# A change to a kernel

A Trainium2 kernel in raw Bass. Each change is traced through the code before it is run; then its result is given, and at the end why.

## The inputs

From the reference program:

~~~python
D_MODEL = 1024
BATCH = 1
SEQ = 1024
DEPTH = 2
GRID_W = 64
D_ATTN = D_MODEL // 2
D_HGRN = D_MODEL // 4
D_CONV = D_MODEL - D_ATTN - D_HGRN
HEAD_DIM = 64
N_HEADS = D_ATTN // HEAD_DIM
N_KV_HEADS = 2
KV_GROUP = N_HEADS // N_KV_HEADS
ROPE_THETA = 10000.0
Q_BLOCK = 128
HGRN_HEAD_DIM = 64
HGRN_HEADS = D_HGRN // HGRN_HEAD_DIM
HGRN_CHUNK = 64
F_MIN = 1e-6
CONV_WIDTH = 31
CONV_PAD = (CONV_WIDTH - 1) // 2
D_FF = ((8 * D_MODEL // 3 + 255) // 256) * 256
EPS = 1e-6
LN_EPS = 1e-5
SPLITS = (D_ATTN, N_KV_HEADS * HEAD_DIM, N_KV_HEADS * HEAD_DIM,
          D_HGRN, D_HGRN, D_HGRN, D_HGRN, D_HGRN, D_CONV, D_CONV)
D_IN_PROJ = int(sum(SPLITS))
SPLIT_IDX = tuple(int(c) for c in np.cumsum(SPLITS)[:-1])
kernel_name = "hybrid_attn_hgrn2_conformer_encoder"
_drawn_inputs = setup_inputs
def setup_inputs(seed: int = 0) -> dict:
    key = jax.random.key(seed)
    ks = jax.random.split(key, 24)
    f32 = jnp.float32
    def gain(k, shape):
        return 1.0 + 0.02 * jax.random.normal(k, shape, f32)
    def bias(k, shape):
        return 0.02 * jax.random.normal(k, shape, f32)
    def dense(k, shape, fan_in):
        return jax.random.normal(k, shape, f32) * fan_in ** -0.5
    return {
        "x": jax.random.normal(ks[0], (BATCH, SEQ, D_MODEL), f32),
        "mix_norm_w": gain(ks[1], (DEPTH, D_MODEL)),
        "w_in": dense(ks[2], (DEPTH, D_MODEL, D_IN_PROJ), D_MODEL),
        "q_norm_w": gain(ks[3], (DEPTH, HEAD_DIM)),
        "k_norm_w": gain(ks[4], (DEPTH, HEAD_DIM)),
        "hgrn_lb_logits": 0.5 * jax.random.normal(ks[5], (DEPTH, 2, D_HGRN), f32),
        "hgrn_gnorm_w": gain(ks[6], (DEPTH, HGRN_HEAD_DIM)),
        "conv_dw_w": dense(ks[7], (DEPTH, CONV_WIDTH, D_CONV), CONV_WIDTH),
        "conv_dw_b": bias(ks[8], (DEPTH, D_CONV)),
        "conv_ln_w": gain(ks[9], (DEPTH, D_CONV)),
        "conv_ln_b": bias(ks[10], (DEPTH, D_CONV)),
        "conv_pw_w": dense(ks[11], (DEPTH, D_CONV, D_CONV), D_CONV),
        "conv_pw_b": bias(ks[12], (DEPTH, D_CONV)),
        "attn_out_norm_w": gain(ks[13], (DEPTH, D_ATTN)),
        "conv_out_norm_w": gain(ks[14], (DEPTH, D_CONV)),
        "w_out": dense(ks[15], (DEPTH, D_MODEL, D_MODEL), D_MODEL),
        "ffn_norm_w": gain(ks[16], (DEPTH, D_MODEL)),
        "w_gate": dense(ks[17], (DEPTH, D_MODEL, D_FF), D_MODEL),
        "w_up": dense(ks[18], (DEPTH, D_MODEL, D_FF), D_MODEL),
        "w_down": dense(ks[19], (DEPTH, D_FF, D_MODEL), D_FF),
    }
def setup_inputs(seed=0):
    import zlib
    import numpy as np
    out = dict(_drawn_inputs(seed))
    spreads = {}
    factors = {'q_norm_w': 4.278,
     'k_norm_w': 4.7,
     'hgrn_gnorm_w': 8.0,
     'conv_ln_w': 4.287,
     'conv_ln_b': 4.122,
     'attn_out_norm_w': 3.235,
     'conv_out_norm_w': 5.447,
     'ffn_norm_w': 3.748,
     'conv_pw_b': 4.9}
    for name, (base, spread) in spreads.items():
        noise = np.random.default_rng([zlib.crc32(name.encode()), seed]).standard_normal(out[name].shape)
        drawn = base * np.exp(spread * noise) if base else spread * noise
        out[name] = __import__('jax').numpy.asarray(drawn.astype(out[name].dtype))
    for name, factor in factors.items():
        out[name] = (out[name] * factor).astype(out[name].dtype)
    return out
~~~

## The kernel

This version passes the check below. Parts that the changes do not touch are left out, as marked.

~~~python
from contextlib import ExitStack
import numpy as np
import concourse.bass as bass
from concourse import mybir
ALU = mybir.AluOpType
ACT = mybir.ActivationFunctionType
AX = mybir.AxisListType
F32 = mybir.dt.float32
F32R = mybir.dt.float32r
U8 = mybir.dt.uint8
U32 = mybir.dt.uint32
BF16 = mybir.dt.bfloat16
P = 128
DEPTH = 2
S = 1024
D = 1024
KT = D // P
HALF = 512
HD = 64
D_ATTN, D_HGRN, D_CONV = 512, 256, 256
# ... lines 21 to 25 left out
D_FF = 2816
FT = D_FF // P
EPS, LN_EPS, F_MIN = 1e-6, 1e-5, 1e-6
C = 128
NC = S // C
# ... lines 31 to 34 left out
IN_ORDER = (18, 16, 19, 17,
# ... lines 36 to 39 left out
JOB_QKV, JOB_GATE, JOB_QV, JOB_G = 4, 10, 14, 18
GROUPS = (8, 8, 6)
N_IN, N_OUT = len(IN_ORDER), D // P
JOBS = N_IN + N_OUT + sum(2 * g + N_OUT for g in GROUPS)
JOB_OUT = N_IN
JOB_FFN = JOB_OUT + N_OUT
W8_PER_LAYER = JOBS - N_OUT
VC = {}
# ... lines 48 to 54 left out
def build(nc, x_in, w8, w6, vecs, lb_in, pw_in, consts, cos_sin_in, masks_in, y):
    with ExitStack() as ctx:
        base = [16512]
        def at(name, offset, shape, dt=F32):
            return nc.alloc_sbuf_tensor_at(name, shape, dt, offset=offset)
        def sb(name, shape, dt=F32, size=4):
            off = base[0]
            n = size
            for d in shape[1:]:
                n *= d
            base[0] += (n + 31) // 32 * 32
            return at(name, off, shape, dt)
        def sem(name):
            return ctx.enter_context(nc.semaphore(name))
        X0 = base[0]
        X = sb("x_res", [P, KT, S])
        H0 = base[0]
        HH = sb("h_hi", [P, KT, S], F32R)
        HL = sb("h_lo", [P, KT, S], F32R)
        WR = sb("w_raw", [P, 2, KT, P])
        WH = sb("w_hi", [P, 2, KT, P], F32R)
        WL = sb("w_lo", [P, 2, KT, P], F32R)
        cst = sb("consts", [P, NCONST])
        vec_all = sb("vec_all", [P, DEPTH, NVEC])
        vec = sb("vec", [P, NVEC])
        pw_all = sb("pw_all", [P, DEPTH, 2 * D_CONV])
        pw = sb("pw", [P, 2, D_CONV])
        masks = sb("masks", [P, 2, 3, C], U8, 1)
        keep = sb("keep", [P, S], BF16, 2)
        lbl = sb("lb_logits", [P, DEPTH, 4])
        lb_all = sb("lb_all", [P, DEPTH, 8])
        lb = sb("lb", [P, 8])
        small = sb("small", [P, 16])
        negmax = sb("negmax", [P, 64])
# ... lines 89 to 94 stand in the diff
        AH = at("act_hi", A0, [P, 8, S], F32R)
        AL = at("act_lo", A0 + 32768, [P, 8, S], F32R)
        T0 = at("tmp0", A0 + 65792, [P, S])
        T1 = at("tmp1", A0 + 65792 + 4096, [P, S])
# ... lines 99 to 106 stand in the diff
        SF = at("gate_b", A0 + 8448, [P, 4, S])
        SN = at("gate_k", A0 + 8448 + 16384, [P, 4, S])
        QV = at("hgrn_qv", A0 + 8448 + 32768, [P, 4, S])
        G = at("hgrn_g", A0 + 8448 + 49152, [P, 2, S])
        QKV = at("qkv", X0, [P, 6, S])
        CA = at("conv_acc", X0 + 24576, [P, 2, S])
        RQ = at("rope_rs", A0, [P, S])
        RT = at("rope_t", A0 + 4096, [P, S])
        RQ2 = at("rope_sq", A0 + 8448 + 49152 + 4096, [P, S])
        CSQ = at("conv_sq", A0, [P, 2, S])
        CR = at("conv_rs", A0 + 65792, [P, S])
        off = H0
        EX, TOK, MS = [], [], []
        for b in range(4):
            EX.append(at(f"ex{b}", off, [P, SLOTS, 2, C])); off += SLOTS * 1024
            TOK.append(at(f"tok{b}", off, [P, 2, 2, C])); off += 2048
            MS.append(at(f"ms{b}", off, [P, 2, 2, C])); off += 2048
        off = H0 + 65536 - 8192
        HO = at("hgrn_o", off, [P, 2, S])
# ... lines 126 to 138 left out
        MIX = [(4 + t, HO[:, t, :]) for t in range(2)] + [(6 + t, CA[:, t, :]) for t in range(2)] + \
              [(t, QKV[:, t, :]) for t in range(4)]
        B01 = ctx.enter_context(nc.psum_tensor("b01", [P, 2, HALF], F32))
        B23 = ctx.enter_context(nc.psum_tensor("b23", [P, 2, HALF], F32))
        B45 = ctx.enter_context(nc.psum_tensor("b45", [P, 2, HALF], F32))
        B67 = ctx.enter_context(nc.psum_tensor("b67", [P, 2, HALF], F32))
        JP = (B01, B23)
        def flat(t):
            return t[:, :, :].rearrange("p a b -> p (a b)")
# ... lines 148 to 150 left out
        s_raw = [sem("w_raw_even"), sem("w_raw_odd")]
        s_whi = sem("w_hi_done")
        s_split = sem("w_split")
        s_job = sem("job_done")
        s_free = [sem("psum_even_free"), sem("psum_odd_free")]
        s_acc = sem("sumsq_ready")
# ... lines 157 to 162 stand in the diff
        s_ah = sem("act_hi_done")
        s_al = sem("act_lo_done")
        s_small = sem("small_ready")
        s_lbe = sem("lb_exp")
        s_passed = sem("waits_passed")
        s_rope = sem("cos_sin_loaded")
# ... lines 169 to 198 left out
        s_ml = sem("mix_lo")
# ... lines 200 to 210 left out
        s_ri = sem("attn_rinv")
        s_pn = sem("attn_p_pool")
        s_pm = sem("attn_p_dve")
        s_pt = sem("attn_pt")
        s_pth = sem("attn_pt_hi")
        s_ptl = sem("attn_pt_lo")
# ... lines 217 to 223 stand in the diff
                    s_oo]
        def tokens(j, b):
            n, d = 2 * j + b // 2, b % 2
            start = n * C if d == 0 else S - C - n * C
            return start, start + C - 1 if d == 0 else start
        def halves(ap, size, d, later):
# ... lines 230 to 234 left out
        def _(sp):
            sp.dma_start(X[:, :, :], x_in).then_inc(s_x, 16)
# ... lines 237 to 239 left out
            for s in counters:
                sp.sem_inc(s, 1)
            def load(src, slot, kt, job):
                sp.wait_ge(s_split, job + 1)
# ... lines 244 to 252 left out
            with sp.Fori(0, DEPTH) as l:
                stream(l, N_IN, 0, l * W8_PER_LAYER, w8)
                stream(l, 2, JOB_OUT, l * W8_PER_LAYER + JOB_OUT, w8)
                sp.wait_ge(s_ml, (l + 1) * 8 + 1)
                sp.wait_ge(s_xst, l * 128 + 16)
                sp.dma_start(X[:, :, :], y).then_inc(s_x, 16)
                stream(l, W8_PER_LAYER - JOB_OUT - 2, JOB_OUT + 2, l * W8_PER_LAYER + JOB_OUT + 2, w8)
                stream(l, N_OUT, W8_PER_LAYER, l * N_OUT, w6)
            sp.wait_ge(s_split, DEPTH * JOBS + 1)
            sp.dma_start(WR[:, 0, :, :], w8[0].rearrange("p (k c) -> p k c", k=KT)).then_inc(s_raw[0], 16)
            sp.wait_ge(s_xst, 16 + DEPTH * 128)
            sp.wait_ge(s_split, DEPTH * JOBS + 3)
        @block.gpsimd
        def _(pool):
            pool.memset(small[:, 8:9], 0.0).then_inc(s_split, 1)
            pool.memset(small[:, 9:10], 0.0).then_inc(s_split, 1)
            def split(slot, job):
                pool.wait_ge(s_whi, job + 2)
# ... lines 271 to 282 stand in the diff
                def exponents(j, b):
                    start, last = tokens(j, b)
                    d = b % 2
                    f = SF[:, 2 * d:2 * d + 2, bass.ds(start, C)]
                    blocks = f.rearrange("p t (n q) -> p t n q", q=LEAF)
                    mid = LEAF // 2 - 1 + d
                    pool.tensor_tensor(EX[b][:, K_LEAF, :, :].rearrange("p t (n q) -> p t n q", q=LEAF),
                                       blocks[:, :, :, mid:mid + 1].to_broadcast([P, 2, C // LEAF, LEAF]), blocks,
                                       ALU.subtract)
                    pool.tensor_tensor(EX[b][:, K_END, :, :],
                                       SF[:, 2 * d:2 * d + 2, bass.ds(last, 1)].to_broadcast([P, 2, C]), f,
                                       ALU.subtract).then_inc(s_pd, 1)
                def keys(j, b):
                    start, _ = tokens(j, b)
                    d, tok = b % 2, bass.ds(start, C)
                    k = SN[:, 2 * d:2 * d + 2, tok]
                    pool.wait_ge(s_he, l * STEPS + 4 * j + b + 2)
                    pool.sem_inc(s_passed, 1)
# ... lines 301 to 311 left out
                def step(j, b, ahead):
                    if b + 3 < ahead:
                        pool.wait_ge(s_ho, l * STEPS + 4 * j + b + 1)
                        pool.sem_inc(s_passed, 1)
# ... lines 316 to 318 left out
                with pool.Fori(0, STEPS // 4 - 1) as j:
# ... lines 320 to 323 left out
                for u in range(16):
                    n = u * 4
                    pool.wait_ge(s_ri, l * 64 + n + 2)
                    pool.sem_inc(s_passed, 1)
                    pool.tensor_scalar(PB[:, u % 2, 0, :], PB[:, u % 2, 0, :], rinv[:, n:n + 1], None,
                                       ALU.mult).then_inc(s_pn, 1)
# ... lines 330 to 344 stand in the diff
        @block.scalar
        def _(act):
            def round_hi(slot, job, count, done):
                act.wait_ge(s_raw[slot], count)
                act.wait_ge(s_job, done + 1)
                act.copy(WH[:, slot, :, :], WR[:, slot, :, :]).then_inc(s_whi, 1)
            round_hi(0, 0, 16, 0)
            def next_hi(par, pair, job):
                act.wait_ge(s_job, job + 1)
                if par == 0:
                    act.wait_ge(s_raw[1], (pair + 1) * 16)
                    act.copy(WH[:, 1, :, :], WR[:, 1, :, :]).then_inc(s_whi, 1)
# ... lines 357 to 364 stand in the diff
                        act.wait_ge(s_job, job + 2)
# ... lines 366 to 372 stand in the diff
            def residual_square(l, done, first, store):
                def evac(j, par, ps):
                    i = done + 2 * j + par
                    tile = X[:, bass.ds(2 * j + par, 1), :].rearrange("p o s -> p (o s)")
                    act.wait_ge(s_free[par], l * (JOBS // 2) + first // 2 + j + 2)
                    act.wait_ge(s_acc, i + 1)
                    act.activation(SQ[:, :], tile, ACT.Square).then_inc(s_sq, 1)
                    if store:
                        act.dma_start(y[:, bass.ds(2 * j + par, 1), :].rearrange("p o s -> p (o s)"),
# ... lines 382 to 384 left out
            act.dma_start(y, X[:, :, :]).then_inc(s_xst, 16)
            act.wait_ge(s_small, 2)
            for k in range(KT):
                if k > 0:
                    act.wait_ge(s_acc, k + 1)
                act.activation(SQ[:, :], X[:, k, :], ACT.Square).then_inc(s_sq, 1)
# ... lines 391 to 402 stand in the diff
                job_pairs(l, JOB_QKV, JOB_GATE - JOB_QKV, to_qkv, to_qkv)
                def rope_square(t):
                    act.wait_ge(s_rst, l * 5 + t + 1)
                    act.activation(RQ2[:, :], QKV[:, t, :], ACT.Square).then_inc(s_rsq, 1)
                def rope_root(t):
                    act.wait_ge(s_rst, l * 5 + t + 2)
                    act.wait_ge(s_rn, l * 5 + t + 1)
                    act.activation(RQ[:, :], flat(B45), ACT.Sqrt, bias=small[:, 2:3] if t < 4 else small[:, 1:2],
                                   scale=1.0 if t < 4 else 1.0 / HD).then_inc(s_rrt, 1)
                for job in range(JOB_GATE, N_IN):
                    par = job % 2
                    next_hi(par, l * (JOBS // 2) + job // 2, l * JOBS + job)
                    if job == JOB_GATE + 1:
                        act.wait_ge(s_dw, (l + 1) * 2 * CONV_WIDTH + 1)
                    if JOB_GATE < job <= JOB_GATE + 5:
                        rope_root(job - JOB_GATE - 1)
# ... lines 419 to 424 left out
                    if job == 17:
                        act.wait_ge(s_ct, l * 4 + 3)
                        act.activation(CR[:, :], flat(B45), ACT.Sqrt, bias=small[:, 3:4],
                                       scale=1.0 / D_CONV).then_inc(s_ca, 1)
                        act.wait_ge(s_gf, l + 2)
                        act.activation(SF[:, :, :], SF[:, :, :], ACT.Ln).then_inc(s_gl, 1)
                    if job == 18:
                        act.wait_ge(s_cv, l * 3 + 3)
                        for t in range(2):
                            ins = act.activation(CA[:, t, :], CA[:, t, :], ACT.Silu,
                                                 bias=vec[:, VC["lnb"] + t:VC["lnb"] + t + 1])
                        ins.then_inc(s_ca, 1)
                    if job == 19:
                        act.wait_ge(s_ct, l * 4 + 4)
                        for t, ps in ((0, B45), (1, B67)):
                            bias = vec[:, VC["pwb"] + t:VC["pwb"] + t + 1]
# ... lines 441 to 443 left out
                    act.wait_ge(s_job, l * JOBS + job + 2)
                    ps = flat(JP[par])
                    if job < JOB_QV:
                        act.activation(SF[:, job - JOB_GATE, :], ps, ACT.Sigmoid)
                        act.activation(SN[:, job - JOB_GATE, :], ps, ACT.Sigmoid, scale=-1.0).then_inc(s_free[par], 1)
                    elif job < JOB_G:
                        act.copy(QV[:, job - JOB_QV, :], ps).then_inc(s_free[par], 1)
                    else:
                        act.activation(G[:, par, :], ps, ACT.Silu).then_inc(s_free[par], 1)
                act.wait_ge(s_ct, l * 4 + 4 + 1)
                act.activation(CR[:, :], flat(B45), ACT.Sqrt, bias=small[:, 1:2],
                               scale=1.0 / D_CONV).then_inc(s_ca, 1)
                act.drain()
# ... lines 457 to 486 left out
                act.drain()
# ... lines 488 to 490 left out
                for t, ps in ((0, B45), (1, B67)):
                    act.wait_ge(s_tp, tp + 1 + t + 1)
                    act.activation(NR[:, t, :], flat(ps), ACT.Sqrt, bias=small[:, 1:2],
                                   scale=1.0 / HD).then_inc(s_ta, 1)
                act.drain()
                for g in range(N_KV):
                    act.copy(KHH[64 * g:64 * g + 64, g, :], QKV[64 * g:64 * g + 64, 4, :]).then_inc(s_kq, 1)
                act.drain()
# ... lines 499 to 507 left out
                def q_hi(u):
                    t, par, h = u // 4, (u // 2) % 2, u % 2
                    if u >= 2:
                        act.wait_ge(s_as, l * 64 + (u - 1) * 4 + 1)
                    r = slice(64 * par, 64 * par + 64)
                    act.copy(QS[r, u % 2, :], QKV[r, t, h * HALF:(h + 1) * HALF]).then_inc(s_qh, 1)
                def o_low(u):
                    act.wait_ge(s_pv, l * 128 + (u + 1) * 8 + 1)
                    if u >= 1:
                        act.wait_ge(s_oo, l * 16 + u + 1)
# ... lines 518 to 523 stand in the diff
                        if v >= 0:
                            for kt in (2 * m, 2 * m + 1):
                                n = v * 8 + kt
                                act.wait_ge(s_pt, l * 128 + n + 2)
                                if n >= 2:
                                    act.wait_ge(s_pv, l * 128 + n)
                                act.copy(PTH[:, kt % 2, :], B45[:, kt % 2, :]).then_inc(s_pth, 1)
                        if u < 16:
# ... lines 532 to 535 left out
                            act.activation(PB[:, u % 2, m, :], flat(JP[m % 2]), ACT.Exp, bias=negmax[:, n:n + 1],
# ... lines 537 to 542 left out
                act.drain()
                act.wait_ge(s_oo, l * 16 + 16 + 1)
                act.activation(SQT[:, :, :], QKV[:, 0:4, :], ACT.Square).then_inc(s_ta, 1)
                for n, (k, src) in enumerate(MIX):
                    if n == 4:
                        act.wait_ge(s_tp, tp + 4)
                        act.activation(NR[:, 0, :], flat(B45), ACT.Sqrt, bias=small[:, 1:2],
                                       scale=1.0 / D_ATTN).then_inc(s_ta, 1)
                    if n >= 4:
                        act.wait_ge(s_mf, l * 4 + n - 2)
                    elif n == 0:
                        act.wait_ge(s_tv, tv + 2)
# ... lines 555 to 575 stand in the diff
                    if gi == len(GROUPS) - 1:
                        update = residual_square(l, 16 + l * 16, first, True)
                        job_pairs(l, first, N_OUT, update, update)
                    else:
                        job_pairs(l, first, N_OUT, nothing, nothing)
                    first += N_OUT
        @block.vector
        def _(dve):
            SUB, MUL, ADD = ALU.subtract, ALU.mult, ALU.add
            def mul(out, a, b):
                return dve.tensor_tensor(out, a, b, MUL)
            dve.memset(small[:, 1:2], EPS)
            dve.memset(small[:, 2:3], EPS * HD)
            dve.memset(small[:, 3:4], LN_EPS)
            dve.memset(small[:, 4:5], 0.0)
            dve.memset(ACC[:, :], 0.0)
            dve.drain()
            dve.memset(small[:, 7:8], 0.0).then_inc(s_small, 1)
            def add_square(i):
                dve.drain()
                dve.wait_ge(s_sq, i + 2)
                dve.tensor_tensor(ACC[:, :], ACC[:, :], SQ[:, :], ADD).then_inc(s_acc, 1)
# ... lines 598 to 605 left out
            dve.drain()
            for i in range(DEPTH):
                dve.tensor_tensor(ll[:, i, :], ll[:, i, :], small[:, 12:16], SUB)
            dve.drain()
            dve.memset(keep[:, ::C], 0.0)
            dve.tensor_copy(small[:, 8:9], ll[:, 0, 0:1]).then_inc(s_small, 1)
            dve.wait_ge(s_lbe, 2)
            dve.tensor_tensor(small[:, 12:16], ll[:, 0, :], ll[:, 1, :], ADD)
            dve.drain()
            dve.reciprocal(small[:, 12:16], small[:, 12:16])
            dve.drain()
            for i in range(DEPTH):
                mul(ll[:, i, :], ll[:, i, :], small[:, 12:16])
            dve.drain()
            dve.tensor_tensor(la[:, 0, 0:4], ll[:, 0, :], ll[:, 0, :], SUB)
            dve.tensor_tensor(la[:, 1, 0:4], ll[:, 0, :], ll[:, 1, :], ADD)
            dve.drain()
            dve.tensor_tensor(la[:, 1, 0:4], la[:, 1, 0:4], ll[:, 0, :], SUB)
            dve.drain()
            for i in range(DEPTH):
                dve.tensor_scalar(la[:, i, 4:8], la[:, i, 0:4], -1.0, 1.0, MUL, ADD)
            dve.drain()
            def col(name, k=0):
# ... lines 629 to 647 stand in the diff
                        if evac:
                            dve.wait_ge(s_job, l * JOBS + first + 2 * j + par + 2)
                            evac(j, par, flat(JP[par]))
            def residual(l, done, stat):
                def evac(j, par, ps):
                    tile = X[:, bass.ds(2 * j + par, 1), :].rearrange("p o s -> p (o s)")
                    dve.tensor_tensor(tile, ps, tile, ADD).then_inc(s_free[par], 1)
# ... lines 655 to 657 left out
            with dve.Fori(0, DEPTH) as l:
                dve.wait_ge(s_job, l * JOBS + 1)
                dve.tensor_copy(vec[:, :], vec_all[:, bass.ds(l, 1), :].rearrange("p o n -> p (o n)"))
                dve.tensor_copy(pw[:, :, :].rearrange("p k n -> p (k n)"),
                                pw_all[:, bass.ds(l, 1), :].rearrange("p o n -> p (o n)"))
                dve.tensor_copy(lb[:, :], lb_all[:, bass.ds(l, 1), :].rearrange("p o n -> p (o n)"))
                dve.drain()
                norm_h(l, 0, "mix")
                dve.drain()
                dve.wait_ge(s_hh, l * 16 + 8 + 1)
                dve.sem_inc(s_passed, 1)
                for t in range(2):
                    dve.memset(U[:, t, 0:PAD], 0.0)
                    dve.memset(U[:, t, PAD + S:PAD + S + PAD], 0.0)
                def glu(j, par, ps):
                    dve.wait_ge(s_free[0], l * (JOBS // 2) + j + 2)
                    u = U[:, bass.ds(j, 1), PAD:PAD + S].rearrange("p o s -> p (o s)")
                    dve.tensor_tensor(u, ps, u, MUL).then_inc(s_free[1], 1)
                job_pairs(l, 0, JOB_QKV, None, glu)
                dve.wait_ge(s_xst, 16 + l * 128)
                dve.sem_inc(s_passed, 1)
                dve.drain()
                for w in range(CONV_WIDTH):
                    for t in range(2):
                        n = 2 * w + t
                        dve.wait_ge(s_dw, l * (2 * CONV_WIDTH) + max(n - 1, 0) + 1)
                        win, tap = U[:, t, w:w + S], col("dww", t * CONV_WIDTH + w)
                        if w == 0:
                            ins = dve.tensor_scalar(CA[:, t, :], win, tap, col("dwb", t), MUL, ADD)
# ... lines 687 to 689 left out
                def rope(t):
# ... lines 691 to 693 left out
                    dve.drain()
                    dve.scalar_tensor_tensor(src, src, col("qn" if t < 4 else "kn"), RQ[:, :], MUL, MUL).then_inc(s_rn, 1)
# ... lines 696 to 698 left out
                    dve.drain()
                    dve.tensor_tensor(src, src, RT[:, :], ADD).then_inc(s_rd, 1)
                dve.drain()
# ... lines 702 to 704 left out
                for par in range(2):
                    dve.wait_ge(s_free[par], l * (JOBS // 2) + JOB_QV // 2 + 1)
# ... lines 707 to 709 left out
                dve.drain()
# ... lines 711 to 718 left out
                dve.drain()
# ... lines 720 to 726 left out
                dve.drain()
                dve.memset(small[:, 7:8], 0.0).then_inc(s_gb, 1)
                dve.wait_ge(s_job, l * JOBS + N_IN + 1)
# ... lines 730 to 733 left out
                def exponents(j, b):
                    start, _ = tokens(j, b)
# ... lines 736 to 750 left out
                def queries(j, b):
                    start, _ = tokens(j, b)
# ... lines 753 to 765 left out
                dve.drain()
# ... lines 767 to 771 left out
                def step(j, b, ahead):
                    d, k = b % 2, l * STEPS + 4 * j + b
                    dve.wait_ge(s_rc, k + 2)
                    for n, (ps, m, part) in enumerate(((B23, 1, 0), (B23, 2, 1), (B45, 0, 0))):
# ... lines 776 to 778 left out
                        dve.sem_inc(s_passed, 1)
                        dve.copy_predicated(
                            MS[b][:, :, :, :], masks[:, d, m, :].unsqueeze(1).unsqueeze(1).to_broadcast([P, 2, 2, C]),
                            ps[:, :, 2 * part * C:2 * (part + 1) * C].rearrange("p a (t c) -> p a t c", t=2)).then_inc(s_cp, 1)
                    if b + 3 < ahead:
                        dve.wait_ge(s_ho, k + 1)
                        dve.sem_inc(s_passed, 1)
                        exponents(j + (b + 3) // 4, (b + 3) % 4)
                    tok = bass.ds(tokens(j, b)[0], C)
                    dve.drain()
                    dve.wait_ge(s_ho, k + 2)
                    dve.sem_inc(s_passed, 1)
# ... lines 791 to 806 left out
                dve.drain()
# ... lines 808 to 810 left out
                dve.drain()
                dve.scalar_tensor_tensor(HO[:, :, :], HO[:, :, :], col("hgn"), NR[:, :, :], MUL, MUL)
                dve.drain()
                mul(HO[:, :, :], HO[:, :, :], G[:, :, :]).then_inc(s_tv, 1)
                dve.drain()
                dve.wait_ge(s_kq, l * 2 + 3)
                for g in range(N_KV):
                    r = slice(64 * g, 64 * g + 64)
                    dve.tensor_tensor(KLL[r, g, :], QKV[r, 4, :], KHH[r, g, :].bitcast(F32), SUB).then_inc(s_kl2, 1)
                dve.wait_ge(s_vh, l + 2)
                dve.tensor_tensor(VST[:, :, :, 1, :], B67[:, :, :].rearrange("p a (b g e) -> p (a b) g e", g=N_KV, e=HD),
                                  VST[:, :, :, 0, :].bitcast(F32), SUB).then_inc(s_vl, 1)
                def q_lo(u):
# ... lines 824 to 826 left out
                    dve.tensor_tensor(QS[o, u % 2, :], QKV[r, t, h * HALF:(h + 1) * HALF],
                                      QS[r, u % 2, :].bitcast(F32), SUB).then_inc(s_ql2, 1)
# ... lines 829 to 833 left out
                def normalise(n):
                    dve.wait_ge(s_ex, l * 64 + n + 2)
                    dve.reciprocal(rinv[:, n:n + 1], rowsum[:, n:n + 1]).then_inc(s_ri, 1)
                    if n % 4:
                        dve.wait_ge(s_ri, l * 64 + n + 2)
                        block_n = PB[:, (n // 4) % 2, n % 4, :]
                        dve.tensor_scalar(block_n, block_n, rinv[:, n:n + 1], None, MUL).then_inc(s_pm, 1)
                q_lo(0)
                q_lo(1)
                for u in range(17):
# ... lines 844 to 846 left out
                    for m in range(4):
                        if u < 16:
                            n = u * 4 + m
                            dve.wait_ge(s_as, l * 64 + n + 2)
                            dve.tensor_reduce(negmax[:, n:n + 1], flat(JP[m % 2]), AX.X, ALU.max, negate=True).then_inc(s_mx, 1)
                        if u < 16 and m > 0:
                            normalise(4 * u + m - 1)
                        if v >= 0:
                            for kt in (2 * m, 2 * m + 1):
                                dve.wait_ge(s_pth, l * 128 + v * 8 + kt + 2)
                                dve.tensor_tensor(PTL[:, kt % 2, :], B45[:, kt % 2, :],
                                                  PTH[:, kt % 2, :].bitcast(F32), SUB).then_inc(s_ptl, 1)
# ... lines 859 to 863 left out
                dve.drain()
                def mixed_lo(n):
                    k, src = MIX[n]
                    dve.wait_ge(s_mh, l * 8 + n + 2)
                    dve.tensor_tensor(HL[:, k, :], src, HH[:, k, :].bitcast(F32), SUB).then_inc(s_ml, 1)
                for n in range(4):
                    mixed_lo(n)
                    if n == 1:
                        dve.drain()
                dve.wait_ge(s_ta, ta + 5 + 1)
                dve.reciprocal(NR[:, 0, :], NR[:, 0, :])
                dve.drain()
                for n in range(4, 8):
                    src = MIX[n][1]
                    dve.scalar_tensor_tensor(src, src, col("attn", n - 4), NR[:, 0, :], MUL, MUL).then_inc(s_mf, 1)
# ... lines 879 to 881 left out
                dve.drain()
                dve.memset(ACC[:, :], 0.0)
                dve.wait_ge(s_x, 16 * (l + 2))
                dve.sem_inc(s_passed, 1)
                update = residual(l, 8 + l * 16, True)
                job_pairs(l, JOB_OUT, N_OUT, update, update)
                dve.drain()
                norm_h(l, 1, "ffn")
                first, pairs = JOB_FFN, 0
                for gi, g in enumerate(GROUPS):
                    def product(j, par, ps):
                        n = l * FT + pairs + j
                        dve.wait_ge(s_free[0], l * (JOBS // 2) + first // 2 + j + 2)
                        dve.wait_ge(s_al, n + 1)
                        mul(T1[:, :], ps, T0[:, :]).then_inc(s_free[1], 1)
                    job_pairs(l, first, 2 * g, None, product)
                    first += 2 * g
                    pairs += g
                    stat = gi == len(GROUPS) - 1
                    if stat:
                        dve.wait_ge(s_al, l * FT + pairs + 1)
                        dve.memset(ACC[:, :], 0.0)
                    update = residual(l, 16 + l * 16, stat)
                    job_pairs(l, first, N_OUT, update, update)
                    dve.drain()
# ... lines 907 to 946 stand in the diff
                        pe.wait_ge(s_rd, l * 5 + t)
                        full(B67, rot, QKV[:, t - 1, :]).then_inc(s_rr, 1)
                    if t < 5:
                        pe.wait_ge(s_rsq, l * 5 + t + 2)
                        if t:
                            pe.wait_ge(s_rrt, l * 5 + t + 1)
                        full(B45, head_ones, RQ2[:, :]).then_inc(s_rst, 1)
                    if job == 15:
                        pe.wait_ge(s_dw, (l + 1) * 2 * CONV_WIDTH + 1)
                        pe.wait_ge(s_rrt, l * 5 + 5 + 1)
                        full(B45, ones, CA[:, 0, :], True, False)
                        full(B45, ones, CA[:, 1, :], False, True).then_inc(s_ct, 1)
                    if job == 16:
                        pe.wait_ge(s_ca, l * 5 + 2)
                        full(B45, ones, CSQ[:, 0, :], True, False)
                        full(B45, ones, CSQ[:, 1, :], False, True).then_inc(s_ct, 1)
# ... lines 963 to 968 left out
                    if job == 19:
                        pe.wait_ge(s_ca, l * 5 + 4 + 1)
                        full(B45, ones, CSQ[:, 0, :], True, False)
                        full(B45, ones, CSQ[:, 1, :], False, True).then_inc(s_ct, 1)
                for par in range(2):
                    pe.wait_ge(s_free[par], l * (JOBS // 2) + N_IN // 2 + 1)
                    pe.sem_inc(s_passed, 1)
# ... lines 976 to 983 left out
                def begin(j, b):
# ... lines 985 to 993 left out
                    scores(B01, 1, b, RECT + 1, RECT + 1).then_inc(s_sc, 1)
                pe.wait_ge(s_ca, l * 5 + 5 + 1)
                begin(0, 0)
                def step(j, b, ahead):
# ... lines 998 to 1001 left out
                    scores(B45, 0, b, K_LEAF, Q_LEAF).then_inc(s_sc, 1)
# ... lines 1003 to 1026 left out
                full(B45, head_ones, SQT[:, 0, :]).then_inc(s_tp, 1)
# ... lines 1028 to 1047 left out
                for u in range(18):
                    v = u - 1
                    for m in range(4):
# ... lines 1051 to 1061 left out
                        if 0 <= v < 16:
                            for kt in (2 * m, 2 * m + 1):
# ... lines 1064 to 1069 left out
                                for z in range(4):
                                    ins = pe.transpose(B45[:, kt % 2, z * P:(z + 1) * P],
                                                       PB[:, v % 2, z, kt * P:(kt + 1) * P], ident)
# ... lines 1073 to 1076 left out
                        if m > 0 and 0 <= v < 16:
                            pv(v, 2 * m - 2)
                            pv(v, 2 * m - 1)
                pe.wait_ge(s_ta, ta + 4 + 1)
                for t in range(4):
                    ins = full(B45, ones, SQT[:, t, :], t == 0, t == 3)
# ... lines 1083 to 1095 stand in the diff
    f = np.float32
    rows = S // GRID_W
    row = np.repeat(np.arange(rows, dtype=f), GRID_W)
    colm = np.tile(np.arange(GRID_W, dtype=f), rows)
    half = HD // 2
    inv = (f(ROPE_THETA) ** (-np.arange(0, half, 2, dtype=f) / f(half))).astype(f)
# ... lines 1102 to 1111 left out
    ones = np.ones((P, P), f)
# ... lines 1113 to 1118 left out
    for d in range(2):
        first, later = (s, t) if d == 0 else (t, s)
# ... lines 1121 to 1125 left out
def kernel(**inputs):
# ... lines 1127 to 1134 left out
    for l in range(DEPTH):
# ... lines 1136 to 1138 left out
        for g in GROUPS:
            pair = np.stack([gate[t0:t0 + g], up[t0:t0 + g]], axis=1).reshape(2 * g, P, KT * P)
# ... lines 1141 to 1171 left out
~~~

## The check

Each version is built for the chip and then run in the instruction-level simulator with its race detector on. The run must end, and the outputs must be finite and agree with the reference within bounds. A version can fail by a data race, a semaphore race, a deadlock, NaN or inf, wrong values, a read of memory that it has not written, or a refusal by the build. The simulator fills memory that was never written with NaN and refuses most reads of bytes that still belong to an earlier tile.

## Change 1, to the kernel above

~~~diff
--- before.py
+++ after.py
@@ -89,6 +89,7 @@
         rowsum = sb("rowsum", [P, 64])
         rinv = sb("rinv", [P, 64])
         state = sb("state", [P, 4, P])
+        tok_stat = sb("tok_stat", [P, 32])
         dec = sb("dec", [P, 4, 2])
         rot, ones, head_ones, ident = (cst[:, i * P:(i + 1) * P] for i in range(4))
         A0 = base[0]
@@ -99,8 +100,7 @@
         cos_sin = at("cos_sin", A0 + 65792, [P, 2, S])
         cos, sin = cos_sin[:, 0, :], cos_sin[:, 1, :]
         SQ, ACC = T0, T1
-        RS = at("rs", A0, [P, S])
-        HT = at("h_tmp", A0 + 4096, [P, 3, S])
+        HT = at("h_tmp", A0, [P, 3, S])
         mask_f32 = at("mask_f32", A0, [P, 2, 3, C])
         UW = 1056
         U = at("conv_u", A0, [P, 2, UW])
@@ -157,6 +157,9 @@
         s_sq = sem("square_done")
         s_stat = sem("norm_stat")
         s_root = sem("norm_root")
+        s_rec = sem("norm_reciprocal")
+        s_bc = sem("norm_broadcast")
+        s_hlp = sem("h_lo_done_pool")
         s_ht = sem("h_f32")
         s_hh = sem("h_hi_done")
         s_hl = sem("h_lo_done")
@@ -217,7 +220,7 @@
         s_pv = sem("attn_pv")
         s_ot = sem("attn_o_lo")
         s_oo = sem("attn_o_done")
-        counters = [s_whi, s_job, *s_free, s_acc, s_sq, s_stat, s_root, s_ht, s_hh, s_hl, s_ah, s_al, s_small, s_lbe,
+        counters = [s_whi, s_job, *s_free, s_acc, s_sq, s_stat, s_root, s_rec, s_bc, s_hlp, s_ht, s_hh, s_hl, s_ah, s_al, s_small, s_lbe,
                     s_rsq, s_rst, s_rrt, s_rn, s_rr, s_rd, s_dw, s_gf, s_gl, s_gb, s_hd, s_pd, s_he, s_qm, s_km, s_tr,
                     s_tok, s_sc, s_rc, s_cp, s_ho, s_st, s_ca, s_cv, s_ct, s_ta, s_tv, s_tp, s_mf, s_mh, s_ml, s_kq, s_kl2, s_kd,
                     s_vt, s_vh, s_vl, s_qh, s_ql2, s_as, s_mx, s_ex, s_ri, s_pn, s_pm, s_pt, s_pth, s_ptl, s_pv, s_ot,
@@ -271,12 +274,21 @@
                 pool.tensor_tensor(WL[:, slot, :, :], WR[:, slot, :, :], WH[:, slot, :, :].bitcast(F32),
                                    ALU.subtract).then_inc(s_split, 1)
             split(0, 0)
+            def norm_lo(l, n):
+                first = l * JOBS + (JOB_FFN if n else 0)
+                split(1, first + 1)
+                for k in range(1, KT, 2):
+                    pool.wait_ge(s_hh, l * 16 + n * 8 + k + 2)
+                    pool.tensor_tensor(HL[:, k, :], HT[:, k % 3, :], HH[:, k, :].bitcast(F32),
+                                       ALU.subtract).then_inc(s_hlp, 1)
+                split(0, first + 2)
             def splits(l, first_job, jobs):
                 with pool.Fori(0, jobs // 2) as j:
                     split(1, l * JOBS + first_job + 2 * j + 1)
                     split(0, l * JOBS + first_job + 2 * j + 2)
             with pool.Fori(0, DEPTH) as l:
-                splits(l, 0, N_IN)
+                norm_lo(l, 0)
+                splits(l, 2, N_IN - 2)
                 pool.wait_ge(s_gb, l + 2)
                 pool.wait_ge(s_job, l * JOBS + N_IN + 1)
                 pool.sem_inc(s_passed, 1)
@@ -330,15 +342,22 @@
                 splits(l, JOB_OUT, N_OUT)
                 first = JOB_FFN
                 pairs = 0
+                def product_lo(j):
+                    pool.wait_ge(s_ah, l * FT + pairs + j + 2)
+                    pool.tensor_tensor(AL[:, bass.ds(j, 1), :].rearrange("p o s -> p (o s)"), T1[:, :],
+                                       AH[:, bass.ds(j, 1), :].rearrange("p o s -> p (o s)").bitcast(F32),
+                                       ALU.subtract).then_inc(s_al, 1)
                 for gi, g in enumerate(GROUPS):
-                    with pool.Fori(0, g) as j:
+                    begun = 1 if gi == 0 else 0
+                    if begun:
+                        norm_lo(l, 1)
+                        product_lo(0)
+                    with pool.Fori(0, g - begun) as i:
+                        j = i + begun
                         job = l * JOBS + first + 2 * j
                         split(1, job + 1)
                         split(0, job + 2)
-                        pool.wait_ge(s_ah, l * FT + pairs + j + 2)
-                        pool.tensor_tensor(AL[:, bass.ds(j, 1), :].rearrange("p o s -> p (o s)"), T1[:, :],
-                                           AH[:, bass.ds(j, 1), :].rearrange("p o s -> p (o s)").bitcast(F32),
-                                           ALU.subtract).then_inc(s_al, 1)
+                        product_lo(j)
                     splits(l, first + 2 * g, N_OUT)
                     first += 2 * g + N_OUT
                     pairs += g
@@ -357,8 +376,16 @@
                 else:
                     act.wait_ge(s_raw[0], (pair + 2) * 16)
                     act.copy(WH[:, 0, :, :], WR[:, 0, :, :]).then_inc(s_whi, 1)
-            def job_pairs(l, first, count, even, odd):
-                with act.Fori(0, count // 2) as j:
+            def job_pairs(l, first, count, even, odd, begun=0):
+                if begun:
+                    job = l * JOBS + first
+                    act.wait_ge(s_job, job + 2)
+                    even(0, 0, flat(JP[0]))
+                    next_hi(1, l * (JOBS // 2) + first // 2, job + 1)
+                    act.wait_ge(s_job, job + 3)
+                    odd(0, 1, flat(JP[1]))
+                with act.Fori(0, count // 2 - begun) as i:
+                    j = i + begun
                     for par, evac in ((0, even), (1, odd)):
                         job = l * JOBS + first + 2 * j + par
                         next_hi(par, l * (JOBS // 2) + first // 2 + j, job)
@@ -366,7 +393,8 @@
                         evac(j, par, flat(JP[par]))
             def norm_hi(l, n):
                 act.wait_ge(s_stat, l * 2 + n + 2)
-                act.activation(RS[:, :], flat(B45), ACT.Sqrt, bias=small[:, 1:2], scale=1.0 / D).then_inc(s_root, 1)
+                act.activation(tok_stat[:, 0:NC], B45[:, 0, 0:NC], ACT.Sqrt, bias=small[:, 1:2],
+                               scale=1.0 / D).then_inc(s_root, 1)
                 for k in range(KT):
                     act.wait_ge(s_ht, l * 16 + n * 8 + k + 2)
                     act.copy(HH[:, k, :], HT[:, k % 3, :]).then_inc(s_hh, 1)
@@ -391,12 +419,13 @@
             act.wait_ge(s_small, 3)
             act.activation(lbl[:, :, :], lbl[:, :, :], ACT.Exp).then_inc(s_lbe, 1)
             with act.Fori(0, DEPTH) as l:
+                next_hi(0, l * (JOBS // 2), l * JOBS)
                 norm_hi(l, 0)
                 act.dma_start(cos_sin[:, :, :], cos_sin_in).then_inc(s_rope, 16)
                 def glu_gate(j, par, ps):
                     act.activation(U[:, bass.ds(j, 1), PAD:PAD + S].rearrange("p o s -> p (o s)"), ps,
                                    ACT.Sigmoid).then_inc(s_free[0], 1)
-                job_pairs(l, 0, JOB_QKV, glu_gate, lambda j, par, ps: None)
+                job_pairs(l, 0, JOB_QKV, glu_gate, lambda j, par, ps: None, 1)
                 def to_qkv(j, par, ps):
                     act.copy(QKV[:, bass.ds(2 * j + par, 1), :].rearrange("p o s -> p (o s)"), ps).then_inc(s_free[par], 1)
                 act.wait_ge(s_xst, 16 + l * 128)
@@ -518,6 +547,7 @@
                     act.copy(OT[:, :], B67[64:128, u % 2, :]).then_inc(s_ot, 1)
                 q_hi(0)
                 q_hi(1)
+                next_hi(0, l * (JOBS // 2) + JOB_OUT // 2, l * JOBS + JOB_OUT)
                 for u in range(17):
                     v = u - 1
                     for m in range(4):
@@ -555,21 +585,18 @@
                         act.wait_ge(s_cv, l * 3 + 4)
                     act.copy(HH[:, k, :], src).then_inc(s_mh, 1)
                 update = residual_square(l, 8 + l * 16, JOB_OUT, False)
-                job_pairs(l, JOB_OUT, N_OUT, update, update)
+                job_pairs(l, JOB_OUT, N_OUT, update, update, 1)
+                next_hi(0, l * (JOBS // 2) + JOB_FFN // 2, l * JOBS + JOB_FFN)
                 norm_hi(l, 1)
                 first, pairs = JOB_FFN, 0
                 for gi, g in enumerate(GROUPS):
-                    with act.Fori(0, g) as j:
-                        job = l * JOBS + first + 2 * j
-                        pair = l * (JOBS // 2) + first // 2 + j
-                        next_hi(0, pair, job)
-                        act.wait_ge(s_job, job + 2)
-                        act.wait_ge(s_free[1], pair + 1)
-                        act.activation(T0[:, :], flat(B01), ACT.Silu).then_inc(s_free[0], 1)
-                        next_hi(1, pair, job + 1)
-                        act.wait_ge(s_free[1], pair + 2)
-                        act.wait_ge(s_job, job + 3)
+                    def silu(j, par, ps):
+                        act.wait_ge(s_free[1], l * (JOBS // 2) + first // 2 + j + 1)
+                        act.activation(T0[:, :], ps, ACT.Silu).then_inc(s_free[0], 1)
+                    def product_hi(j, par, ps):
+                        act.wait_ge(s_free[1], l * (JOBS // 2) + first // 2 + j + 2)
                         act.copy(AH[:, bass.ds(j, 1), :].rearrange("p o s -> p (o s)"), T1[:, :]).then_inc(s_ah, 1)
+                    job_pairs(l, first, 2 * g, silu, product_hi, 1 if gi == 0 else 0)
                     first += 2 * g
                     pairs += g
                     nothing = lambda j, par, ps: None
@@ -629,19 +656,23 @@
                 return vec[:, VC[name] + k:VC[name] + k + 1]
             def norm_h(l, n, name):
                 dve.wait_ge(s_root, l * 2 + n + 2)
-                dve.reciprocal(RS[:, :], RS[:, :])
-                dve.drain()
+                dve.reciprocal(tok_stat[:, NC:2 * NC], tok_stat[:, 0:NC]).then_inc(s_rec, 1)
+                dve.wait_ge(s_bc, l * 2 + n + 2)
                 def scaled(k):
                     if k >= 3:
-                        dve.wait_ge(s_hl, l * 16 + n * 8 + k - 1)
-                    dve.scalar_tensor_tensor(HT[:, k % 3, :], X[:, k, :], col(name, k), RS[:, :], MUL,
+                        if k % 2:
+                            dve.wait_ge(s_hl, l * 8 + n * 4 + (k - 3) // 2 + 2)
+                        else:
+                            dve.wait_ge(s_hlp, l * 8 + n * 4 + (k - 3) // 2 + 2)
+                    dve.scalar_tensor_tensor(HT[:, k % 3, :], X[:, k, :], col(name, k), flat(B45), MUL,
                                              MUL).then_inc(s_ht, 1)
                 scaled(0)
                 for k in range(KT):
                     if k + 1 < KT:
                         scaled(k + 1)
-                    dve.wait_ge(s_hh, l * 16 + n * 8 + k + 2)
-                    dve.tensor_tensor(HL[:, k, :], HT[:, k % 3, :], HH[:, k, :].bitcast(F32), SUB).then_inc(s_hl, 1)
+                    if k % 2 == 0:
+                        dve.wait_ge(s_hh, l * 16 + n * 8 + k + 2)
+                        dve.tensor_tensor(HL[:, k, :], HT[:, k % 3, :], HH[:, k, :].bitcast(F32), SUB).then_inc(s_hl, 1)
             def job_pairs(l, first, count, even, odd):
                 with dve.Fori(0, count // 2) as j:
                     for par, evac in ((0, even), (1, odd)):
@@ -907,40 +938,64 @@
                     first += N_OUT
         @block.tensor
         def _(pe):
-            def norm_stat(count, sem_out):
-                pe.wait_ge(s_acc, count + 1)
-                for h in range(2):
-                    ins = pe.matmul(B45[:, h, :], ones, ACC[:, h * HALF:(h + 1) * HALF], start=True, stop=True)
-                ins.then_inc(sem_out, 1)
-            def product(ps, par, xh, xl, order, ready=None):
+            def broadcast(ps, columns):
+                for c, values in enumerate(columns):
+                    ins = pe.matmul(ps[:, c // 4, c % 4 * P:(c % 4 + 1) * P], values, ident, start=True, stop=True)
+                return ins
+            def norm_stat(l, n):
+                pe.wait_ge(s_acc, l * 16 + n * 8 + 8 + 1)
+                for c in range(NC):
+                    ins = pe.matmul(B45[:, 0, c:c + 1], ACC[:, c * C:(c + 1) * C], ones[:, 0:1], start=True, stop=True)
+                ins.then_inc(s_stat, 1)
+                pe.wait_ge(s_rec, l * 2 + n + 2)
+                broadcast(B45, [tok_stat[:, NC + c:NC + c + 1].to_broadcast([P, P]) for c in range(NC)]).then_inc(s_bc, 1)
+            def tiles(ps, par, xh, xl, order, ready=None, begin=True, end=True):
                 for n, k in enumerate(order):
                     if ready:
-                        pe.wait_ge(ready[0], ready[1] + n + 2)
+                        ready(k)
                     for z, (w, x) in enumerate(((WL, xh), (WH, xl), (WH, xh))):
                         for h in range(2):
                             ins = pe.matmul(ps[:, h, :], w[:, par, k, :], x[:, k, h * HALF:(h + 1) * HALF],
-                                            start=(n == 0 and z == 0), stop=(n == len(order) - 1 and z == 2))
-                ins.then_inc(s_job, 1)
-            def jobs(l, first, count, xh, xl, order, s_k, k0):
+                                            start=(begin and n == 0 and z == 0),
+                                            stop=(end and n == len(order) - 1 and z == 2))
+                if end:
+                    ins.then_inc(s_job, 1)
+            def first_pair(l, first, order, ready):
+                for par in range(2):
+                    pe.wait_ge(s_split, l * JOBS + first + par + 3)
+                    pe.wait_ge(s_free[par], l * (JOBS // 2) + first // 2 + 1)
+                for k in order[:4]:
+                    tiles(JP[0], 0, HH, HL, [k], ready, k == order[0], False)
+                    tiles(JP[1], 1, HH, HL, [k], None, k == order[0], False)
+                tiles(JP[0], 0, HH, HL, order[4:], ready, False, True)
+                tiles(JP[1], 1, HH, HL, order[4:], None, False, True)
+            def jobs(l, first, count, xh, xl, order, ready=None):
                 with pe.Fori(0, count // 2) as j:
                     for par in range(2):
                         pe.wait_ge(s_split, l * JOBS + first + 2 * j + par + 3)
                         pe.wait_ge(s_free[par], l * (JOBS // 2) + first // 2 + j + 1)
-                        product(JP[par], par, xh, xl, order, None if par else (s_k, k0))
+                        tiles(JP[par], par, xh, xl, order, None if par else ready)
             def full(ps, lhsT, tile, start=True, stop=True):
                 for h in range(2):
                     ins = pe.matmul(ps[:, h, :], lhsT, tile[:, h * HALF:(h + 1) * HALF], start=start, stop=stop)
                 return ins
             pe.wait_ge(s_const, 16 * 5)
             with pe.Fori(0, DEPTH) as l:
-                norm_stat(8 + l * 16, s_stat)
+                norm_stat(l, 0)
                 order = list(range(KT))
-                jobs(l, 0, JOB_QKV, HH, HL, order, s_hl, l * 16)
-                jobs(l, JOB_QKV, JOB_GATE - JOB_QKV, HH, HL, order, s_hl, l * 16)
+                def h_ready(n):
+                    def ready(k):
+                        if k % 2:
+                            pe.wait_ge(s_hlp, l * 8 + n * 4 + k // 2 + 2)
+                        else:
+                            pe.wait_ge(s_hl, l * 8 + n * 4 + k // 2 + 2)
+                    return ready
+                first_pair(l, 0, order, h_ready(0))
+                jobs(l, 2, JOB_GATE - 2, HH, HL, order)
                 for job in range(JOB_GATE, N_IN):
                     pe.wait_ge(s_split, l * JOBS + job + 3)
                     pe.wait_ge(s_free[job % 2], l * (JOBS // 2) + job // 2 + 1)
-                    product(JP[job % 2], job % 2, HH, HL, order)
+                    tiles(JP[job % 2], job % 2, HH, HL, order)
                     t = job - JOB_GATE
                     if 1 <= t <= 5:
                         pe.wait_ge(s_rn, l * 5 + t + 1)
@@ -1083,13 +1138,21 @@
                 ins.then_inc(s_tp, 1)
                 pe.wait_ge(s_ex, (l + 1) * 64 + 1)
                 pe.sem_inc(s_passed, 1)
-                jobs(l, JOB_OUT, N_OUT, HH, HL, [k for k, _ in MIX], s_ml, l * 8)
-                norm_stat(16 + l * 16, s_stat)
+                def mix_ready(k):
+                    pe.wait_ge(s_ml, l * 8 + [t for t, _ in MIX].index(k) + 2)
+                first_pair(l, JOB_OUT, [k for k, _ in MIX], mix_ready)
+                jobs(l, JOB_OUT + 2, N_OUT - 2, HH, HL, order)
+                norm_stat(l, 1)
                 first, pairs = JOB_FFN, 0
-                for g in GROUPS:
-                    jobs(l, first, 2 * g, HH, HL, order, s_hl, l * 16 + 8)
+                for gi, g in enumerate(GROUPS):
+                    begun = 1 if gi == 0 else 0
+                    if begun:
+                        first_pair(l, first, order, h_ready(1))
+                    jobs(l, first + 2 * begun, 2 * (g - begun), HH, HL, order)
                     first += 2 * g
-                    jobs(l, first, N_OUT, AH, AL, list(range(g)), s_al, l * FT + pairs)
+                    def act_ready(k):
+                        pe.wait_ge(s_al, l * FT + pairs + k + 2)
+                    jobs(l, first, N_OUT, AH, AL, list(range(g)), act_ready)
                     first += N_OUT
                     pairs += g
 def _tables():
~~~

### Trace

1. The hunks, in the diff's order.
- New `tok_stat` [P,32], 128 bytes, ahead of `A0`.
- `RS` is dropped. `HT` moves from `A0 + 4096` to `A0`.
- New semaphores `s_rec`, `s_bc`, `s_hlp`, all put in `counters`.
- Pool: `norm_lo` takes the odd k of `HL`.
- Pool FFN: `product_lo`, with its first trip peeled off.
- Act: `job_pairs(..., begun)`, square root on `B45[:, 0, 0:NC]`, `next_hi` hoisted at three places, the FFN loop folded into `job_pairs`.
- DVE `norm_h`: reciprocal on 8 columns, scale read from `B45`, only even k of `HL`.
- PE: `broadcast`, a new `norm_stat`, `tiles`, `first_pair`, and readiness as a callable.

2. Space. Does the 128-byte growth fit? `X`, `HH`, `HL` and the three W tiles end at 16512 + 98304 + 24576 = 139392. Adding `cst` 2048 (if NCONST is 512), the vectors about 1152 (NVEC is left out), `pw_all` 4096, `pw` 2048, `masks` 768, `keep` 2048, small tiles 448, `rowsum` and `rinv` 512, `state` 2048, `dec` 32 and `tok_stat` 128 gives about 154720. The furthest printed tile above `A0` ends at 65792 + 8192 = 73984, so the total is about 228704 against 229376 (224 KiB). It fits under those assumed constants.

3. Statistic and broadcast. `matmul(B45[:, 0, c:c+1], ACC[...], ones[:, 0:1])` gives out[m,0] = the sum over partitions of ACC for token c*128+m. Eight groups with `start=True` share a bank. The Trainium skill's PSUM page says such a start clears written bits and not data, and none of the groups accumulates further, so all eight columns survive. The root goes to `tok_stat[:, 0:8]` and the reciprocal to `tok_stat[:, 8:16]`. The broadcast computes out[m,n] = sum over k of rec[k]·ident[k,n] = rec[n] in every partition, at bank c//4, column c%4*128. That is the right layout for `flat(B45)`. PE overwrites the bank after `s_rec`, which follows `s_root`, so Act's read of it is over. DVE reads after `s_bc`. These lines close.

4. Progress at the start of layer 0. `s_split` is 2 after the two Pool memsets and 3 after `split(0, 0)`. Act `round_hi` brings `s_whi` to 2 and `next_hi(0, 0, 0)` brings it to 3. Pool `split(1, 1)` waits for 3 and raises `s_split` to 4. `first_pair` wants 3 and 4, so it is served. `split(0, 2)` wants `s_whi` 4, which comes from `next_hi(1, 0, 1)` after job 0 (`s_job` 2). Pool reaches that split after its odd tiles, on which job 0 depends, so no cycle forms. At FFN the order is `norm_lo(l, 1)`, then `product_lo(0)`, and Act raises `s_ah` after `next_hi(1)`. This closes too.

5. Order of `first_pair`. Each job of the pair has its own tile, `B01` or `B23`. `begin` is set at `order[0]` only, and the end comes in the last call. `ready(k)` for k=0 waits `s_hl` ≥ l*8+n*4+2, and for k=7 waits `s_hlp` ≥ l*8+n*4+5. There are four increments of each per norm and 8 per layer, so the counts match. Does `HH[k]` need its own wait? The `HL` writer waited on `s_hh` first, which covers it.

6. Ring of `HT` slots inside `norm_h`. `scaled(3)` reuses slot 0 and waits for `s_hl` of k=0. `scaled(4)` reuses slot 1 and waits `s_hlp` base+2, meaning k=1. `scaled(5)` waits `s_hl` base+3 (k=2), `scaled(6)` waits `s_hlp` base+3 (k=3), and `scaled(7)` reuses slot 1 and waits `s_hl` base+4 (k=4). The ring itself is correct. What stays open on exit: DVE has waited for Pool's k=1 and k=3 only. Nothing in `norm_h` waits for Pool's reads at k=5 (slot 2) or k=7 (slot 1).

7. Who writes those bytes next? After `norm_h(l, 0, "mix")`, DVE runs `dve.drain()`, `dve.wait_ge(s_hh, l * 16 + 8 + 1)`, then `dve.memset(U[:, t, 0:PAD], 0.0)` and `dve.memset(U[:, t, PAD + S:PAD + S + PAD], 0.0)`. `U` is at `A0`, [P,2,1056], so row t=1 starts at byte 1056*4 = 4224. With PAD 15, the right pad of row 0 covers bytes 4156 to 4216 and the left pad of row 1 covers 4224 to 4284. `HT` is now also at `A0`, so slot 1 is bytes 4096 to 8192. Both pads fall inside slot 1. The right pad of row 1, at 8380 to 8440, falls inside slot 2, which Pool reads for k=5.

8. Is Pool's read over by then? Pool at k=7 does `pool.wait_ge(s_hh, l * 16 + n * 8 + k + 2)`, which for l=0 is 9, and then reads `HT[:, 1, :]`, raising `s_hlp` to 5. DVE's wait on `s_hh` is also for 9. That covers Act's copy from slot 1 and nothing of Pool's. Both engines are released by the same increment. `dve.drain()` empties only DVE. The `sem_inc(s_passed, 1)` is an increment and makes DVE wait for nothing. The lines from `norm_h` to the memsets are printed without a gap, and none waits on `s_hlp`.

9. Did the older code have this hole? There DVE itself made every `HL[k]`, so the drain ended those reads, and `s_hh` ended Act's. The move of odd k to Pool removed that cover. The engines are ordered only by semaphores, so the read of slot 1 and the pad writes are unordered in layer 0 and again in layer 1.

10. Does the second norm share it? After `norm_h(l, 1, "ffn")`, `HT` is overwritten by Act's `AH` copy. That follows `s_free[1]` from the DVE product, which follows job 1, which needed every `HL`. This one is ordered. Act's `glu_gate` write into `U` likewise follows `s_job` of job 0, which needed `s_hlp` 5. Only the pad memsets are exposed.

11. Other moves, briefly. `mask_f32` shares `A0` with `HT` slot 0; its reader is in lines left out, so no finding is made. `next_hi` for `JOB_OUT`, hoisted before attention, waits for all input jobs, and its slot is loaded by `stream(l, 2, JOB_OUT, ...)`, which stands ahead of the `s_ml` wait. Whether attention tiles overlie the W tiles is in lines left out.

12. Weighing. Steps 2 to 5 find no refusal, hang or wrong count. Steps 7 and 8 find DVE's memsets of the `U` pads unordered against Pool's read of `HT` slot 1 at k=7, and no printed wait orders them on any schedule. It arises in the first norm of layer 0, before any projection job finishes. The forecast is a data race reported between Pool's subtraction and DVE's memset.

Verdict before the run: it fails with a data race (chance of passing: 4 in 100).

### Result

The version read memory that it had not written, or went out of bounds.

~~~text
RuntimeError: Attempt to read data for sbuf tensor h_tmp_77 (id: 34) accessed memory that's potentially conflicting with
  - conv_u_79 (line 59, 
~~~

## Trying a fix

Trace steps 7 and 8 found this: `h_tmp` is `HT`, `conv_u` is `U`, and the message, cut after "(line 59,", fits Pool's late odd-k read. DVE must wait for all four odd tiles of this norm before the pad memsets; step 10 clears the second norm.

~~~diff
--- before.py
+++ after.py
@@ -697,4 +697,5 @@
                 dve.drain()
                 dve.wait_ge(s_hh, l * 16 + 8 + 1)
+                dve.wait_ge(s_hlp, l * 8 + 4 + 1)
                 dve.sem_inc(s_passed, 1)
                 for t in range(2):
~~~

`s_hlp` starts at 1 and gains 8 per layer, so `l * 8 + 5` is reached exactly when k=7 is done. Pool's odd tiles need nothing that DVE does after `norm_h`, so no cycle forms. The next increment follows a later `s_ht`, hence this wait. No space changes. The remaining risk is a second fault in left-out lines, likely around the earlier `next_hi` or the new `HT` base. Chance of passing: 85 in 100.

The patched version passed the check.

The pass confirms that the wait closes the stale read and hangs nothing in the simulator; the patched version was not run on a chip. It cures the fault: the order after k=5 and k=7 is what it adds. The left pad of row 0 lies in slot 0 and needs neither, but it waits with the others. No other printed place needs the wait. The risk that the forecast laid on left-out lines was a guess.

## Why change 1 failed

A semaphore value orders only work that finished before the increment it counts. `s_hh` counts Act's copies, and none of them waits for Pool's reads at k=5 and k=7, so it cannot vouch for those. Before the change DVE made every `HL[k]`, and its own `dve.drain()` ended those reads.

A chip can be harmed: the Trainium skill's architecture page says engines synchronize only through semaphores, so Pool could read zeros and leave the negated `HH` value in `HL` (not run).

The trace in hindsight. Steps 6 to 8 reached the real cause, and their offsets and counts hold on a recount. Step 12 went wrong: "The forecast is a data race reported between Pool's subtraction and DVE's memset." It took a missing order to be reported as a race, without asking which check would meet it first.

The printed text named the other possible report. `U` and `HT` are separate tensors that `at(...)` places on the same bytes, and the check refuses a read of bytes that are another tile's. The order could also be weighed. After the shared `s_hh` value DVE has little ahead of memsets of 15 columns, while Pool has a two-input subtraction over 1024 columns left, and perhaps k=5 too. The memsets of the slot 1 pads can therefore land before Pool's read at k=7, and then the read meets bytes that are now `U`'s, which is what the message reports.

To carry over. When part of a tile's reads moves to another engine, check that every later write to those bytes, under any tensor's name, follows the new reader's increment, by a wait on its own semaphore or on a count that can only come after it, since the old engine's drain no longer covers it. With two named tensors on the same bytes, a reader that runs late can be refused as reading another tile's data before any race is reported.
